# A change to a kernel

A Trainium2 kernel in Tile. Each change is traced through the code before it is run; then its result is given, and at the end why.

## The inputs

From the reference program:

~~~python
D_MODEL = 2048
BATCH = 1
SEQ = 512
DEPTH = 1
DEC_BATCH = 8
DEC_SEQ = 4
PAST_LEN = 4096
PAGE_SIZE = 128
MIX_WIDTH = D_MODEL
ATTN_WIDTH = MIX_WIDTH // 2
POOL_WIDTH = MIX_WIDTH - ATTN_WIDTH
HEAD_DIM = 64
N_HEADS_A = ATTN_WIDTH // HEAD_DIM
DILATED_CONFIGS = ((128, 1), (512, 4), (2048, 16))
MAX_WINDOW = max(w for w, _ in DILATED_CONFIGS)
BLOCK = 128
POOL_WINDOWS = (2, 4, 8, 16)
N_POOL_GROUPS = len(POOL_WINDOWS)
POOL_GROUP_DIM = POOL_WIDTH // N_POOL_GROUPS
POOL_STATE = max(POOL_WINDOWS) - 1
NUM_BUCKETS = 32
MAX_DISTANCE = MAX_WINDOW
D_FF = -(-8 * D_MODEL // (3 * 256)) * 256
IN_COLS = 3 * ATTN_WIDTH + POOL_WIDTH
EPS = 1e-6
kernel_name = "hymba_dilated_pool_decoder_step"
_drawn_inputs = setup_inputs
def setup_inputs(seed: int = 0) -> dict:
    key = jax.random.key(seed)
    ks = jax.random.split(key, 16)
    win_cache = min(MAX_WINDOW, PAST_LEN)
    nrm = jax.random.normal
    f32 = jnp.float32
    return {
        "x_prompt": nrm(ks[0], (BATCH, SEQ, D_MODEL), f32),
        "x_sample": nrm(ks[1], (DEC_BATCH, DEC_SEQ, D_MODEL), f32),
        "cache_k": nrm(ks[2], (DEPTH, DEC_BATCH, win_cache, N_HEADS_A, HEAD_DIM), f32),
        "cache_v": nrm(ks[3], (DEPTH, DEC_BATCH, win_cache, N_HEADS_A, HEAD_DIM), f32),
        "state_pool": nrm(ks[4], (DEPTH, DEC_BATCH, POOL_STATE, POOL_WIDTH), f32),
        "rel_bias": 0.5 * nrm(ks[5], (NUM_BUCKETS, N_HEADS_A), f32),
        "norm_mix": 1.0 + 0.05 * nrm(ks[6], (DEPTH, D_MODEL), f32),
        "w_in": nrm(ks[7], (DEPTH, D_MODEL, IN_COLS), f32) * D_MODEL ** -0.5,
        "w_pool": nrm(ks[8], (DEPTH, N_POOL_GROUPS, POOL_GROUP_DIM, POOL_GROUP_DIM), f32) * POOL_GROUP_DIM ** -0.5,
        "pool_scale": 1.0 + 0.05 * nrm(ks[9], (DEPTH, POOL_WIDTH), f32),
        "w_out": nrm(ks[10], (DEPTH, MIX_WIDTH, D_MODEL), f32) * MIX_WIDTH ** -0.5,
        "norm_ffn": 1.0 + 0.05 * nrm(ks[11], (DEPTH, D_MODEL), f32),
        "w_gate": nrm(ks[12], (DEPTH, D_MODEL, D_FF), f32) * D_MODEL ** -0.5,
        "w_up": nrm(ks[13], (DEPTH, D_MODEL, D_FF), f32) * D_MODEL ** -0.5,
        "w_down": nrm(ks[14], (DEPTH, D_FF, D_MODEL), f32) * D_FF ** -0.5,
        "norm_final": 1.0 + 0.05 * nrm(ks[15], (D_MODEL,), f32),
    }
def setup_inputs(seed=0):
    import zlib
    import numpy as np
    out = dict(_drawn_inputs(seed))
    spreads = {}
    factors = {}
    for name, (base, spread) in spreads.items():
        noise = np.random.default_rng([zlib.crc32(name.encode()), seed]).standard_normal(out[name].shape)
        drawn = base * np.exp(spread * noise) if base else spread * noise
        out[name] = __import__('jax').numpy.asarray(drawn.astype(out[name].dtype))
    for name, factor in factors.items():
        out[name] = (out[name] * factor).astype(out[name].dtype)
    return out
~~~

## The kernel

This version passes the check below. Parts that the changes do not touch are left out, as marked.

~~~python
import math
from collections import deque
from contextlib import ExitStack
import numpy as np
import concourse.bass as bass
import concourse.tile as tile
from concourse import mybir
F32 = mybir.dt.float32
F32R = mybir.dt.float32r
AF = mybir.ActivationFunctionType
ALU = mybir.AluOpType
AX = mybir.AxisListType
PSUM = bass.MemoryType.PSUM
DRAM = bass.MemoryType.DRAM
P = 128
DM = 2048
KT = DM // P
SEQ = 512
DB, DT = 8, 4
NS = DB * DT
TOK = SEQ + NS
HALF = TOK // 2
H, DH = 16, 64
FF = 5632
NFF = FF // P
NB = 32
WC = 2048
EPS = 1e-6
NEG = -1.0e30
CONFIGS = ((128, 1), (512, 4), (2048, 16))
POOL_W = (2, 4, 8, 16)
PST = 15
KEYS = [i for i in range(WC - 512) if i % 16 < DT] + list(range(WC - 512, WC))
NK = len(KEYS)
NJ = NK // P
NL = NK + NS
HL = NL // 2
# ... lines 38 to 45 stand in the diff
    v = np.log(np.float32(d) / np.float32(NB // 2)) / np.float32(math.log(WC / (NB // 2))) * np.float32(NB // 2)
    return min(NB // 2 + int(v), NB - 1)
def mult(d):
    return sum(1 for w, s in CONFIGS if 0 <= d <= w and d % s == 0)
def split12(x):
    m, e = np.frexp(np.float64(x))
    hi = np.ldexp(np.round(m * 4096) / 4096, e)
    return np.float32(hi), np.float32(np.float64(x) - hi)
def constants():
    c = {}
    c33 = np.zeros((NB + 1, 640), np.float32)
    for x in range(640):
        d = 511 - x
        n = mult(d)
        if n:
            c33[bucket(d), x] = 1.0
            c33[NB, x] = math.log(n)
        else:
            c33[NB, x] = NEG
    c["c33"] = c33
    boh = np.zeros((P, NL), np.float32)
    brow = np.zeros((16, NL), np.float32)
    for k in range(NL):
        for t in range(DT):
            d = WC + t - KEYS[k] if k < NK else t - (k - NK) % DT
            n = mult(d)
# ... lines 72 to 81 left out
    r = np.arange(P)
    rh, rb, rl, rt = r // 64, r // 8 % 8, r // 4 % 2, r % 4
    sel = np.zeros((16, P), np.float32)
# ... lines 85 to 89 left out
    c["delta"] = (r[:, None] // NB == np.arange(DT)[None]).astype(np.float32)
    vm = (rb[:, None, None] % 4 == np.arange(4)[None, :, None]) & (rl[:, None, None] == np.arange(P)[None, None] // 64)
    c["vmask"] = vm.astype(np.float32)
    c["sel64"] = ((rh * 32 + rb * 4 + rt)[:, None] == np.arange(64)[None]).astype(np.float32)
    c["rcnt"] = np.ascontiguousarray(np.broadcast_to(1.0 / np.arange(1, 17, dtype=np.float32), (P, 16)))
    c["ident"] = np.eye(P, dtype=np.float32)
    return c
class Stream:
    def __init__(self, nc, pool, units, width, ahead_dma, ahead_prep, held):
        self.nc, self.pool, self.units, self.width = nc, pool, units, width
        self.ahead_dma, self.ahead_prep, self.held = ahead_dma, ahead_prep, held
        self.nd = self.nh = self.np = self.nu = 0
        self.lead = 1
        self.raw, self.parts = {}, {}
    def load(self, upto):
        while self.nd < min(len(self.units), upto):
            ap = self.units[self.nd]
            t = self.pool.tile([P, self.width, P], F32, tag="raw", name="raw", bufs=self.ahead_dma)
            self.nc.sync.dma_start(t[:, :ap.shape[1]], ap)
            self.raw[self.nd] = (t, ap.shape[1])
            self.nd += 1
    def prep(self, upto):
        nc = self.nc
        bufs = self.ahead_prep + self.held + 1
        upto = min(len(self.units), upto)
        while self.np < upto:
            while self.nh < min(len(self.units), self.np + 1 + self.lead):
                self.load(self.nh + 1)
                t, n = self.raw.pop(self.nh)
                hi = self.pool.tile([P, self.width, P], F32R, tag="whi", name="whi", bufs=bufs)
                nc.scalar.activation(hi[:, :n], t[:, :n], AF.Copy)
                self.parts[self.nh] = (t, hi, n)
                self.nh += 1
            t, hi, n = self.parts[self.np]
            lo = self.pool.tile([P, self.width, P], F32R, tag="wlo", name="wlo", bufs=bufs - 1)
            nc.vector.tensor_sub(lo[:, :n], t[:, :n], hi[:, :n].bitcast(F32))
            self.parts[self.np] = (hi, lo, n)
            self.np += 1
    def next(self):
        self.prep(self.nu + 1 + self.ahead_prep)
        self.load(self.np + self.ahead_dma)
        return self.take()
    def take(self):
        r = self.parts.pop(self.nu)
        self.nu += 1
        return r
def program(ctx, tc, a):
    nc = tc.nc
    ctx.enter_context(tc.manual_schedule())
    def pool(name, side="left", **k):
        return tc.tile_pool(name=name, bufs=1, side=side, **k)
    cst = ctx.enter_context(pool("cst"))
    dr = ctx.enter_context(tc.tile_pool(name="dr", bufs=1, space=DRAM))
    pacc = ctx.enter_context(tc.tile_pool(name="pacc", bufs=1, space=PSUM))
    dma = nc.sync.dma_start
# ... lines 145 to 150 left out
    fd = dr.tile([H, 640], F32, name="fd")
    mixd = [dr.tile([P, TOK], F32, name=f"mixd{i}") for i in range(KT)]
    x1d = [dr.tile([P, TOK], F32, name=f"x1d{i}") for i in range(KT)]
    def two(t):
        return t.rearrange("p (a b) -> p a b", a=2)
    def acc_tile():
        return pacc.tile([P, 2, 512], F32, tag="acc", name="acc", bufs=2)
    def mm3(acc, wh, wl, xh, xl, i, kt, start, stop):
        for h in range(2):
            c = slice(h * HALF, (h + 1) * HALF)
            o = acc[:, h, :HALF]
            nc.tensor.matmul(o, wh[:, i, :], xh[:, kt, c], start=start, stop=False)
            nc.tensor.matmul(o, wh[:, i, :], xl[:, kt, c], start=False, stop=False)
            nc.tensor.matmul(o, wl[:, i, :], xh[:, kt, c], start=False, stop=stop)
    eps = cst.tile([P, 1], F32, name="eps")
    nc.gpsimd.memset(eps, EPS)
    first = cst.tile([P, 1], F32, name="first")
    nc.scalar.activation(first, eps, AF.Copy)
    def inv_rms_steps(pool, ssum, banks, out=None):
# ... lines 170 to 173 left out
        for k, c in enumerate(cols):
# ... lines 175 to 181 left out
        nc.vector.scalar_tensor_tensor(s, s, -0.5, v, op0=ALU.mult, op1=ALU.mult)
        nc.vector.scalar_tensor_tensor(r, s, 1.5, r, op0=ALU.add, op1=ALU.mult)
        yield
        yield
        for k, c in enumerate(cols):
            f = k * P
            w = min(P, n - f)
            o = banks[1][:, f:f + w] if f + w <= 512 else banks[0][:, :w]
            nc.tensor.matmul(o, r[:, k:k + 1].to_broadcast([P, P]), ident[:, f - c:f - c + w], start=True, stop=True)
        yield
        if out is not None:
            nc.vector.tensor_copy(out[:, :512], banks[1])
            nc.vector.tensor_copy(out[:, 512:], banks[0][:, :n - 512])
    def inv_rms(*args):
        for _ in inv_rms_steps(*args):
            pass
    UW = 4
    NU = KT // UW
    u_order = U_ORDER
    order = []
    for hp in range(8):
        order += [hp, 8 + hp, 16 + hp]
    order += [24 + ft for ft in u_order]
    col = lambda w, nt, u: w[nt][:, UW * u:UW * u + UW, :]
    units = []
    for u in range(NU):
        units += [col(a["w_in"], nt, u) for nt in order[:2]]
    for nt in order[2:]:
        units += [col(a["w_in"], nt, u) for u in range(NU)]
# ... lines 211 to 217 stand in the diff
    hp_ = pa.enter_context(pool("hp"))
    hH = hp_.tile([P, KT, TOK], F32R, name="hH")
    hL = hp_.tile([P, KT, TOK], F32R, name="hL")
    rinv = hp_.tile([P, TOK], F32, name="rinv")
    ep = pa.enter_context(pool("ep"))
    psx = ExitStack()
    pS = psx.enter_context(tc.tile_pool(name="pS", bufs=1, space=PSUM))
    qT, kT, vT, spl = {}, {}, {}, {}
    def q_out(hp, acc):
        qT[hp] = ep.tile([P, TOK], F32, name="qT", tag="tA")
        nc.vector.scalar_tensor_tensor(two(qT[hp]), acc[:, :, :HALF], DH ** -0.5, two(rinv), op0=ALU.mult, op1=ALU.mult)
    def k_out(hp, acc):
        kT[hp] = ep.tile([P, TOK], F32, name="kT", tag="tB")
        nc.vector.tensor_mul(two(kT[hp]), acc[:, :, :HALF], two(rinv))
        dma(a["k"][hp], kT[hp])
    def project(acc):
        for u in range(NU):
            wh, wl, _ = ws.next()
            for i in range(UW):
                kt = UW * u + i
                mm3(acc, wh, wl, hH, hL, i, kt, kt == 0, kt == KT - 1)
                yield
    accq, acck = acc_tile(), acc_tile()
    with pool("st", side="right") as sp:
        rb33 = sp.tile([NB + 1, H], F32, name="rb33")
# ... lines 243 to 246 left out
        f_sb = ep.tile([H, 640], F32, name="f_sb", tag="pm")
        ssum = sp.tile([P, TOK], F32, name="ssum")
        xts = [None] * KT
        def load_x(lo, hi):
            for kt in range(lo, hi):
                xts[kt] = sp.tile([P, TOK], F32, name="xt", tag="xt", bufs=KT)
                dma(xts[kt], a["xT"][kt])
        def norm_step(kt):
            x = xts[kt]
            gcol = gains[:, 0, kt:kt + 1]
            nc.scalar.activation(hH[:, kt, :], x, AF.Copy, scale=gcol)
            nc.vector.scalar_tensor_tensor(hL[:, kt, :], x, gcol, hH[:, kt, :].bitcast(F32), op0=ALU.mult,
                                           op1=ALU.subtract)
        def square_step(kt):
            if kt == 0:
                nc.scalar.activation(ssum, xts[kt], AF.Square)
            else:
                sq = sp.tile([P, TOK], F32, name="sq", tag="sq", bufs=2)
                nc.scalar.activation(sq, xts[kt], AF.Square)
                nc.vector.tensor_add(ssum, ssum, sq)
        load_x(0, 1)
        ws.load(2)
        load_x(1, 4)
        ws.load(4)
        load_x(4, 8)
        ws.lead = 0
        norm_step(0)
        ws.prep(2)
        norm_step(1)
        ws.load(6)
        load_x(8, 12)
        for u in range(NU):
            wq, wk = ws.take(), ws.take()
            for i in range(UW):
                kt = UW * u + i
# ... lines 282 to 285 left out
                if i >= 2:
                    ws.prep(2 * u + 1 + i)
                    ws.load(2 * u + 5 + i)
                if kt == 3:
                    load_x(12, KT)
                for acc, w in ((accq, wq), (acck, wk)):
                    mm3(acc, w[0], w[1], hH, hL, i, kt, kt == 0, kt == KT - 1)
# ... lines 293 to 300 left out
        ws.lead = 1
# ... lines 302 to 305 left out
        for i, _ in enumerate(project(accv)):
# ... lines 307 to 315 left out
    at = ra.enter_context(pool("at", side="right"))
# ... lines 317 to 366 left out
        for _ in range(4):
# ... lines 368 to 562 left out
        for _ in range(3):
# ... lines 564 to 626 left out
    def pool_weights(g):
        raw = wpp[g]
# ... lines 629 to 635 left out
        for _ in range(2):
# ... lines 637 to 651 left out
    def run(gen, n=10 ** 6):
        r = 0
        for _ in range(n):
            r = next(gen, -1)
            if r == -1:
                return -1
        return r or 0
# ... lines 659 to 668 left out
    def tick(lo, hi):
# ... lines 670 to 679 left out
        while samples and clock["s"] < (d - S_FROM) * S_STEPS / (S_TO - S_FROM):
            r = run(samples[0], 1)
            if r < 0:
                samples.popleft()
            elif r == 0:
                break
            clock["s"] += 1
    for hp in range(8):
        for out in (q_out, k_out, v_out):
            acc = accv
            if hp:
                acc = acc_tile()
                for _ in project(acc):
                    tick(SPAN * hp, SPAN * hp + SPAN - 2)
            if hp or out is v_out:
                out(hp, acc)
# ... lines 696 to 698 left out
        prompt.append(prompt_steps(hp))
        if hp % 2:
            samples.append(sample_steps(hp // 2))
    pool_load(u_order[0] // 2)
    state_load(u_order[0])
    dma(psc, a["pool_scale"])
    dma(rcnt, a["rcnt"])
    def to_dram(kt, m):
        dma(mixd[kt], m)
    def mix_in(kt, t):
        nc.scalar.activation(mH[:, kt], t, AF.Copy)
        nc.vector.tensor_sub(mL[:, kt], t, mH[:, kt].bitcast(F32))
    staged = deque()
    def mix_load():
        if mixes:
            kt = mixes.popleft()
            t = mx.tile([P, TOK], F32, name="mst", tag="mt", bufs=5)
            dma(t, mixd[kt])
            staged.append((kt, t))
    pb = ExitStack()
    ctx_b = ctx.enter_context(ExitStack())
    mixes = deque()
    pools = deque()
    pp = [pS, 1]
    for n, ft in enumerate(u_order):
        if n == 6:
            finish(prompt)
            while samples:
                run(samples.popleft())
            ra.close()
            psx.close()
            mx = ctx_b.enter_context(pool("mx", side="right"))
            mp = pb.enter_context(pool("mp", side="right"))
            mH = mp.tile([P, KT, TOK], F32R, name="mH")
            mL = mp.tile([P, KT, TOK], F32R, name="mL")
            pp[:] = [pb.enter_context(tc.tile_pool(name="pw", bufs=1, space=PSUM)), 2]
            mixes.extend(list(range(8)) + [8 + f for f in u_order[:4]])
            for _ in range(4):
                mix_load()
        acc = acc_tile()
        for i, _ in enumerate(project(acc)):
            tick(8 * SPAN, 8 * SPAN + 3 * KT)
            if pools and run(pools[0], 1) < 0:
                pools.popleft()
            if staged and i % 2 and (n > 6 or i > 5):
                mix_in(*staged.popleft())
                mix_load()
        if n % 2 == 0:
            pool_weights(ft // 2)
        elif n < 7:
            pool_load(u_order[n + 1] // 2)
        pools.append(u_out(ft, acc))
        run(pools[0], 1)
        if n % 2:
            pools.append(pool_out(ft // 2, pp, to_dram if n < 4 else mix_in))
    m_order = list(range(8)) + [8 + f for f in u_order]
    HK = KT // 2
    B11, B21, T2, T1, T3, T4 = range(6)
    bH = bL = None
    HF = NFF // 2
# ... lines 759 to 767 stand in the diff
            self.seq = [x for n, x in enumerate(seq) if x[0] < len(pairs) and x not in seq[:n]]
            self.np = self.nh = self.nl = 0
            self.q, self.s, self.parts, self.bank, self.cp = {}, {}, {}, {}, {}
            self.later = deque()
        def load(self, upto):
# ... lines 773 to 801 stand in the diff
                nc.vector.tensor_sub(lo, x, hi.bitcast(F32))
# ... lines 803 to 814 stand in the diff
                    x = r("a11")
                elif p == self.P2:
# ... lines 817 to 826 stand in the diff
                    x = self.q.pop((i, "s1", u))
                elif p == self.P7:
                    x = self.q.pop((i, "s3", u))
                elif p == self.P4:
                    x = self.q.pop((i, "a22", u))
                else:
                    x = new("s4")
                    nc.vector.tensor_add(x, self.q.pop((i, "a12", u)), self.s.pop((i, u)))
                hi = wpa.tile([P, UW, P], F32R, tag="whi", name="whi", bufs=5)
                nc.scalar.activation(hi, x, AF.Copy)
                self.parts[self.nh] = (x, hi)
# ... lines 838 to 872 stand in the diff
    def ff_out(wn, i, p, o):
        if p == wn.P1:
            cur[i] = (fp if i % 4 == 0 else mx).tile([P, 2, TOK], F32, name="gu", tag="h" if i % 2 == 0 else "t")
        r = cur[i]
        c = lambda x, y: r[:, x, y * HALF:(y + 1) * HALF]
        if p in (wn.P1, wn.P6, wn.P7):
            t = fp.tile([P, HALF], F32, name="cp", tag=f"cp{p}")
            nc.scalar.activation(t, o, AF.Copy)
            wn.cp[i, p] = t
        if p == wn.P2:
            nc.vector.tensor_add(c(0, 0), o, wn.cp.pop((i, wn.P1)))
        elif p == wn.P7:
            nc.vector.scalar_tensor_tensor(c(1, 1), wn.bank[i, "Z"][:, :HALF], -1.0, wn.cp.pop((i, wn.P7)),
                                           op0=ALU.mult, op1=ALU.subtract)
        elif p == wn.P4:
            nc.scalar.activation(c(1, 0), o, AF.Copy, scale=-1.0)
        elif p == wn.P3:
            nc.vector.tensor_add(c(0, 1), o, wn.cp.pop((i, wn.P6)))
            for n in range(2):
                wn.later.append(lambda n=n: nc.vector.tensor_mul(r[:, n], r[:, n], rinv2))
            if i % 2 == 0:
                wn.later.append(lambda: nc.scalar.activation(r, r, AF.Silu))
            else:
                g = cur.pop(i - 1)
                del cur[i]
                for n in range(2):
                    wn.later.append(lambda n=n: nc.vector.tensor_mul(g[:, n], g[:, n], r[:, n]))
                wn.later.append(lambda: dma(gd[i // 2], g))
    xs = {}
    nts = [nt for i in range(HK) for nt in (i, i + HK)]
    def load_x2(n):
        if n < KT:
            xs[n] = mx.tile([P, TOK], F32, name="xr", tag="mt", bufs=5)
            dma(xs[n], a["xT"][nts[n]])
    later = deque()
    def flush(n=10 ** 6):
# ... lines 909 to 915 stand in the diff
        acc = acc_tile()
        for u in range(NU):
            wh, wl, _ = ws.next()
            flush(3)
            if n == KT - 1 and u == 0:
                for w in ("a11", "a12"):
                    wn.load_unit(0, w, 0)
                    wn.load_unit(0, w, 1)
            if n == KT - 1 and u == NU - 1:
                wn.prep(2)
            for i in range(UW):
                j = UW * u + i
                if pools and run(pools[0], 1) < 0:
                    pools.popleft()
                mm3(acc, wh, wl, mH, mL, i, m_order[j], j == 0, j == KT - 1)
        if bH is None:
            assert not pools
            pa.close()
            bp = ctx_b.enter_context(pool("bp"))
            bH = [bp.tile([P, HK, HALF], F32R, name=f"bH{i}", tag=f"bH{i}") for i in range(6)]
            bL = [bp.tile([P, HK, HALF], F32R, name=f"bL{i}", tag=f"bL{i}") for i in range(6)]
            rinv2 = bp.tile([P, TOK], F32, name="rinv2")
            ssum2 = bp.tile([P, TOK], F32, name="ssum2")
        if n == KT - 1:
            wn.prep(3)
        x1 = mx.tile([P, TOK], F32, name="x1", tag="mt", bufs=5)
        nc.vector.tensor_add(two(x1), acc[:, :, :HALF], two(xs.pop(n)))
        dma(x1d[nt], x1)
        if n % 2 == 0:
            h = mx.tile([P, 2, TOK], F32, name="h", tag="h")
        later.append(lambda n=n, nt=nt, h=h, x1=x1:
                     nc.scalar.activation(h[:, n % 2], x1, AF.Copy, scale=gains[:, 1, nt:nt + 1]))
        def square(n=n, x1=x1):
            if n == 0:
                nc.scalar.activation(ssum2, x1, AF.Square)
            else:
                sq = mx.tile([P, TOK], F32, name="sq2", tag="mt", bufs=5)
                nc.scalar.activation(sq, x1, AF.Square)
                later.append(lambda: nc.vector.tensor_add(ssum2, ssum2, sq))
        later.append(square)
        if n % 2:
            t = mx.tile([P, 4, HALF], F32, name="t", tag="t")
            q = lambda i, j, h=h: h[:, i, j * HALF:(j + 1) * HALF]
            subs = [(q(0, 0), 1.0, q(0, 1)), (q(1, 1), -1.0, t[:, 0]), (q(1, 1), 1.0, q(0, 1)), (q(1, 0), -1.0, t[:, 1])]
            xs6 = [q(0, 0), q(1, 0), t[:, 1], t[:, 0], t[:, 2], t[:, 3]]
            k = n // 2
            high = lambda b, k=k, x=xs6: nc.scalar.activation(bH[b][:, k], x[b], AF.Copy)
            low = lambda b, k=k, x=xs6: nc.vector.tensor_sub(bL[b][:, k], x[b], bH[b][:, k].bitcast(F32))
            sub = lambda i, s=subs, t=t: nc.vector.scalar_tensor_tensor(t[:, i], *s[i], op0=ALU.mult, op1=ALU.subtract)
            todo = [(high, B11), (high, B21), (sub, 0), (sub, 1), (low, B11), (low, B21), (high, T2), (high, T1),
                    (low, T2), (low, T1), (sub, 2), (sub, 3), (high, T3), (high, T4), (low, T3), (low, T4)]
            later.extend([lambda f=f, x=x: f(x) for f, x in todo])
    flush(8)
    wn.prep(4)
# ... lines 970 to 976 stand in the diff
    for w in ("a11", "a12"):
        for u in range(2):
            wn.load_unit(1, w, u)
    wn.load(1)
    b22H = fp.tile([P, HK, HALF], F32R, name="b22H")
    b22L = fp.tile([P, HK, HALF], F32R, name="b22L")
    for p, n in ((wn.P1, B11), (wn.P2, B21), (wn.P6, T2), (wn.P5, T1), (wn.P7, T3), (wn.P4, T4)):
        ops[p] = (bH[n], bL[n])
    ops[wn.P3] = (b22H, b22L)
    b22 = {}
    rms = deque()
    def between(n):
        if n in (1, 2):
            flush(5)
        if n == 3:
            racc = acc_tile()
            rms.append(inv_rms_steps(fp, ssum2, (racc[:, 0], racc[:, 1]), rinv2))
        if rms and run(rms[0], 1) < 0:
            rms.popleft()
        if 1 <= n < 5:
            for k in (2 * n - 2, 2 * n - 1):
                b22[k] = mx.tile([P, HALF], F32, name="b22", tag="mt", bufs=5)
                dma(b22[k], x1d[HK + k][:, HALF:])
        if 3 <= n < 7:
            for k in (2 * n - 6, 2 * n - 5):
                gcol = gains[:, 1, HK + k:HK + k + 1]
# ... lines 1003 to 1015 stand in the diff
            return lambda: nc.vector.tensor_sub(gL[:, f], t, gH[:, f].bitcast(F32))
# ... lines 1017 to 1023 stand in the diff
            dma(t, gd[ff % HF][:, ff // HF])
            staged.append((f % UW, t, groups[-1]))
            if low:
                low()
                low = None
            if len(staged) > 2:
                low = split()
            yield
        while low or staged:
            if low:
# ... lines 1034 to 1102 stand in the diff
        nc.vector.tensor_mul(o, o, rinv3[:, None, :].to_broadcast([P, n, HALF]))
        dma(a["y"][nt:nt + n, :, h * HALF:(h + 1) * HALF].rearrange("n p c -> p n c"), o)
    for h in range(2):
        c = slice(h * HALF, (h + 1) * HALF)
        for nt in range(KT):
            if h == 0:
                last_load(nt + 3)
                last_high(nt + 2)
                last_low(nt + 1)
            o = acc4()[:, 0, :HALF]
            wh, wl = lastw[nt // 4]
            for i in range(UW):
                j = nt % 4 * UW + i
                nc.tensor.matmul(o, wh[:, j], gH[:, i, c], start=(i == 0), stop=False)
                nc.tensor.matmul(o, wh[:, j], gL[:, i, c], start=False, stop=False)
                nc.tensor.matmul(o, wl[:, j], gH[:, i, c], start=False, stop=(i == UW - 1))
            x = x2[:, nt, c]
            nc.vector.tensor_add(x, o, x)
            if squares:
                nc.vector.tensor_add(*squares.popleft())
# ... lines 1123 to 1129 stand in the diff
            if todo and nt > 1:
                todo.popleft()()
        racc = acc_tile()
        rms = inv_rms_steps(fq, ssum3[:, c], (racc[:, 0], racc[:, 1]))
        todo.extend([lambda r=rms: next(r, None)] * 4)
        todo.extend([lambda r=racc[:, 1, :HALF], h=h, nt=nt: scaled(r, h, nt, 2) for nt in range(0, KT, 2)])
    nc.vector.tensor_add(*squares.popleft())
    while todo:
        todo.popleft()()
def kernel(**inputs):
    import concourse.bacc as bacc
    from concourse.bass_utils import run_bass_kernel_spmd
    i = {k: np.asarray(v) for k, v in inputs.items()}
    con = np.ascontiguousarray
    def tiles(w):
        k, n = w.shape
        return con(w.reshape(k // P, P, n // P, P).transpose(2, 1, 0, 3))
    x = np.concatenate([i["x_prompt"][0], i["x_sample"].reshape(NS, DM)], 0)
    ins = constants()
    ins["xT"] = con(x.T.reshape(KT, P, TOK))
    ins["w_in"] = tiles(i["w_in"][0])
    wo = i["w_out"][0].reshape(KT, P, DM)
    ins["w_out"] = tiles(wo[list(range(8)) + [8 + f for f in U_ORDER]].reshape(DM, DM))
    ins["w_gate"] = tiles(i["w_gate"][0])
    ins["w_up"] = tiles(i["w_up"][0])
    ins["w_down"] = tiles(i["w_down"][0].reshape(NFF, P, DM)[F_ORDER].reshape(FF, DM))
    ins["w_pool"] = con(i["w_pool"][0].reshape(4, 2, P, 256).transpose(2, 0, 1, 3))
    ins["pool_scale"] = con(i["pool_scale"][0].reshape(8, P).T)
    g = np.stack([i["norm_mix"][0], i["norm_ffn"][0], i["norm_final"]])
# ... lines 1159 to 1163 left out
    ins["ck0"], ins["ck1"] = con(ck[..., :HL]), con(ck[..., HL:])
    cv = i["cache_v"][0][:, KEYS].reshape(DB, NJ, P, 4, 2, P)
    ins["cv"] = con(cv.transpose(3, 1, 2, 4, 0, 5)).reshape(4, NJ, P, 2, DB * P)
    outs = {"y": (KT, P, TOK), "k": (8, P, TOK), "v": (8, P, TOK), "pp": (8, P, PST), "sp": (8, P, DB, PST)}
# ... lines 1168 to 1171 left out
    with tile.TileContext(nc) as tc, ExitStack() as ctx:
        program(ctx, tc, a)
    res = run_bass_kernel_spmd(nc, [ins], core_ids=[0]).results[0]
    y = res["y"].reshape(DM, TOK).T
    k = res["k"].reshape(H * DH, TOK).T
    v = res["v"].reshape(H * DH, TOK).T
    pp = res["pp"].reshape(8 * P, PST).T
    sp = res["sp"].reshape(8 * P, DB, PST).transpose(1, 2, 0)
    return (con(y[:SEQ])[None], con(y[SEQ:]).reshape(DB, DT, DM),
            con(k[:SEQ]).reshape(1, 1, SEQ, H, DH), con(v[:SEQ]).reshape(1, 1, SEQ, H, DH), con(pp)[None, None],
            con(k[SEQ:]).reshape(1, DB, DT, H, DH), con(v[SEQ:]).reshape(1, DB, DT, H, DH), con(sp)[None])
~~~

## The check

Each version is built for the chip and then run in the instruction-level simulator with its race detector on. The run must end, and the outputs must be finite and agree with the reference within bounds. A version can fail by a data race, a semaphore race, a deadlock, NaN or inf, wrong values, a read of memory that it has not written, or a refusal by the build. The simulator fills memory that was never written with NaN and refuses most reads of bytes that still belong to an earlier tile. Tile gives a tile its slot at its first write; tiles of one tag take their slots in the order in which the code first writes them, while other ready work may be reordered; a deadlock over slots is found when the kernel is built.

## Change 1, to the kernel above

~~~diff
--- before.py
+++ after.py
@@ -38,8 +38,8 @@
 NK1 = HL - NS
 PIECE = 2048
 U_ORDER = [6, 7, 4, 5, 2, 3, 0, 1]
-CHUNK = 12
-F_ORDER = list(range(12)) + list(range(22, 34)) + list(range(12, 21)) + list(range(34, 37)) + [21] + list(range(37, 44))
+PARTS = ((False, 0, 8), (True, 8, 8), (False, 16, 4), (True, 20, 8), (False, 28, 4), (True, 32, 8), (False, 40, 4))
+F_ORDER = [22 * h + c // 2 + i for _, c, n in PARTS for h in range(2) for i in range(n // 2)]
 def bucket(d):
     if d < NB // 2:
         return max(d, 0)
@@ -211,7 +211,6 @@
     for i in range(KT // 2):
         for nt in (i, i + KT // 2):
             units += [col(a["w_out"], nt, u) for u in range(NU)]
-    chunks = [(0, CHUNK), (CHUNK, CHUNK), (2 * CHUNK, CHUNK), (3 * CHUNK, UW), (3 * CHUNK + UW, UW)]
     pa = ExitStack()
     wpa = ctx.enter_context(pool("wpa"))
     ws = Stream(nc, wpa, units, UW, 4, 2, 2)
@@ -759,9 +758,10 @@
     class Winograd:
         P1, P2, P6, P5, P7, P4, P3 = range(7)
         ORDER = (P2, P6, P5, P7, P1, P4, P3)
-        def __init__(self, pairs, raw, ops, sums, out):
-            self.pairs, self.raw, self.ops, self.sums, self.out = pairs, raw, ops, sums, out
-            seq = [(0, self.P1), (0, self.P2), (1, self.P1), (1, self.P2)]
+        def __init__(self, pairs, n_units, raw, ops, sums, out, cold):
+            self.pairs, self.nu, self.raw, self.ops, self.sums, self.out = pairs, n_units, raw, ops, sums, out
+            self.cold = cold
+            seq = [(0, self.P1), (0, self.P2), (1, self.P1), (1, self.P2)] if cold else [(0, self.P1)]
             for i in range(len(pairs)):
                 for p in self.ORDER:
                     seq.append((i + 1, p) if p == self.P1 else (i, p))
@@ -773,29 +773,30 @@
             while self.nl < min(upto, len(self.pairs)):
                 i = self.nl
                 for what in ("a11", "a12", "s1", "s3", "a22"):
-                    for u in range(2):
+                    for u in range(self.nu):
                         self.load_unit(i, what, u)
                 self.nl += 1
         def load_unit(self, i, what, u):
             if (i, what, u) in self.q:
                 return
-            pool, tag, bufs = self.raw[{(0, "a12"): "a11", (1, "a11"): "a12"}.get((i, what), what)]
+            swap = {(0, "a12"): "a11", (1, "a11"): "a12"} if self.cold else {}
+            pool, tag, bufs = self.raw[swap.get((i, what), what)]
             t = pool.tile([P, UW, P], F32, name=what, tag=tag, bufs=bufs)
-            w, n0, n1 = self.pairs[i]
+            w, n0, n1, k1, k2 = self.pairs[i]
             def part(r, c):
-                k = (HK if c == 2 else 0) + UW * u
+                k = (k2 if c == 2 else k1) + UW * u
                 return w[n1 if r == 2 else n0][:, k:k + UW, :]
             terms = {"a11": ((1, 1),), "a12": ((1, 2),), "a22": ((2, 2),), "s1": ((2, 1), (2, 2)),
                      "s3": ((2, 1), (1, 1))}[what]
             dma(t, part(*terms[0]))
-            if i:
+            if i or not self.cold:
                 for x in terms[1:]:
                     nc.gpsimd.dma_start(t, part(*x), accum_op=ALU.add)
             self.q[i, what, u] = t
         def prep(self, upto):
-            upto = min(upto, 2 * len(self.seq))
+            upto = min(upto, self.nu * len(self.seq))
             while self.np < upto:
-                while self.nh < min(2 * len(self.seq), self.np + 2) and self.ready(self.nh):
+                while self.nh < min(self.nu * len(self.seq), self.np + 2) and self.ready(self.nh):
                     self.high()
                 x, hi = self.parts[self.np]
                 lo = wpa.tile([P, UW, P], F32R, tag="wlo", name="wlo", bufs=4)
@@ -803,12 +804,12 @@
                 self.parts[self.np] = (hi, lo)
                 self.np += 1
         def ready(self, n):
-            (i, p), u = self.seq[n // 2], n % 2
+            (i, p), u = self.seq[n // self.nu], n % self.nu
             needs = {self.P1: "a11", self.P2: "a12", self.P6: "a22"}
             return p not in needs or (i, needs[p], u) in self.q
         def high(self):
             if True:
-                (i, p), u = self.seq[self.nh // 2], self.nh % 2
+                (i, p), u = self.seq[self.nh // self.nu], self.nh % self.nu
                 r = lambda what: self.q[i, what, u]
                 new = lambda tag: self.sums.tile([P, UW, P], F32, name=tag, tag=tag, bufs=2)
                 if p == self.P1:
@@ -817,10 +818,10 @@
                     x = r("a12")
                 elif p == self.P6:
                     x = self.s[i, u] = new("s2")
-                    if i == 0:
+                    if i == 0 and self.cold:
                         nc.vector.tensor_add(r("s1"), r("s1"), r("a22"))
                     nc.vector.tensor_add(x, r("s1"), r("a11"))
-                    if i == 0:
+                    if i == 0 and self.cold:
                         nc.vector.tensor_add(r("s3"), r("s3"), r("a11"))
                     del self.q[i, "a11", u]
                 elif p == self.P5:
@@ -838,35 +839,36 @@
                 self.nh += 1
         def run(self, between=None):
             for n, (i, p) in enumerate(self.seq):
-                if p == self.P1 and i != 1:
+                if p == self.P1 and not (self.cold and i == 1):
                     self.load(i + 2)
-                if (i, p) == (0, self.P4):
+                if (i, p) == (0, self.P4) and self.cold:
                     self.load(3)
                 name = {self.P2: "Y", self.P5: "Z", self.P3: "Z"}.get(p, "X")
                 start = p in (self.P1, self.P2, self.P5)
                 if start:
                     self.bank[i, name] = pC.tile([P, 512], F32, name=name, tag=name, bufs=2 if name == "X" else 1)
                 o = self.bank[i, name][:, :HALF]
-                bh, bl = self.ops(p)
-                for u in range(2):
-                    self.prep(2 * n + u + 3)
+                for u in range(self.nu):
+                    self.prep(self.nu * n + u + 3)
                     ahead = self.nh - 1
-                    if self.later and self.seq[ahead // 2][1] not in (self.P6, self.P7, self.P3):
+                    if self.later and self.seq[ahead // self.nu][1] not in (self.P6, self.P7, self.P3):
                         self.later.popleft()()
-                    wh, wl = self.parts.pop(2 * n + u)
+                    wh, wl = self.parts.pop(self.nu * n + u)
                     for j in range(UW):
                         k = UW * u + j
-                        first, last = start and k == 0, k == HK - 1
-                        nc.tensor.matmul(o, wh[:, j], bh[:, k], start=first, stop=False, skip_group_check=True)
-                        nc.tensor.matmul(o, wh[:, j], bl[:, k], start=False, stop=False, skip_group_check=True)
-                        nc.tensor.matmul(o, wl[:, j], bh[:, k], start=False, stop=last, skip_group_check=True)
+                        bh, bl = self.ops(p, k)
+                        first, last = start and k == 0, k == UW * self.nu - 1
+                        nc.tensor.matmul(o, wh[:, j], bh, start=first, stop=False, skip_group_check=True)
+                        nc.tensor.matmul(o, wh[:, j], bl, start=False, stop=False, skip_group_check=True)
+                        nc.tensor.matmul(o, wl[:, j], bh, start=False, stop=last, skip_group_check=True)
                 if between:
                     between(n)
                 self.out(self, i, p, o)
     fc = ExitStack()
+    pcx = ExitStack()
     pC = None
     gd = [dr.tile([P, 2, TOK], F32, name=f"gd{i}") for i in range(HF)]
-    pairs = [(a[w], p, p + HF) for p in range(HF) for w in ("w_gate", "w_up")]
+    pairs = [(a[w], p, p + HF, 0, HK) for p in range(HF) for w in ("w_gate", "w_up")]
     raws = {"a11": (wpa, "raw", 4)}
     ops = {}
     cur = {}
@@ -909,7 +911,7 @@
         while later and n:
             later.popleft()()
             n -= 1
-    wn = Winograd(pairs, raws, lambda p: ops[p], None, ff_out)
+    wn = Winograd(pairs, 2, raws, lambda p, k: [x[:, k] for x in ops[p]], None, ff_out, True)
     load_x2(0)
     for n, nt in enumerate(nts):
         load_x2(n + 1)
@@ -970,7 +972,7 @@
     flush(3)
     pb.close()
     fp = fc.enter_context(pool("fp", side="right"))
-    pC = fc.enter_context(tc.tile_pool(name="pC", bufs=1, space=PSUM))
+    pC = pcx.enter_context(tc.tile_pool(name="pC", bufs=1, space=PSUM))
     for w in ("a12", "s1", "s3", "a22"):
         raws[w] = (fp, w, 4)
     wn.sums = fp
@@ -1003,13 +1005,11 @@
                 nc.scalar.activation(b22H[:, k], b22[k], AF.Copy, scale=gcol)
                 nc.vector.scalar_tensor_tensor(b22L[:, k], b22[k], gcol, b22H[:, k].bitcast(F32), op0=ALU.mult,
                                                op1=ALU.subtract)
-    ws2 = Stream(nc, wpa, [a["w_down"][nt][:, k:k + UW, :] for c, n in chunks[:-1] for nt in range(KT)
-                           for k in range(c, c + n, UW)], UW, 4, 2, 2)
-    parts = {}
-    def load_g(ci):
-        c0, n = chunks[ci]
-        groups, staged = [], deque()
-        parts[ci] = groups
+    def stream(c0, n):
+        return Stream(nc, wpa, [a["w_down"][nt][:, k:k + UW, :] for nt in range(KT) for k in range(c0, c0 + n, UW)],
+                      UW, 4, 2, 2)
+    def load_g(c0, n, tags, groups):
+        staged = deque()
         def split():
             f, t, (gH, gL) = staged.popleft()
             nc.scalar.activation(gH[:, f], t, AF.Copy)
@@ -1017,7 +1017,7 @@
         low = None
         for f in range(n):
             if f % UW == 0:
-                b = 3 * (ci % 2) + f // UW
+                b = tags[f // UW]
                 groups.append(tuple(bp.tile([P, UW, TOK], F32R, name=f"g{x}{b}", tag=f"b{x}{b}") for x in "HL"))
             t = mx.tile([P, TOK], F32, name="gst", tag="mt", bufs=5)
             ff = F_ORDER[c0 + f]
@@ -1034,69 +1034,151 @@
                 low()
             low = split() if staged else None
             yield
-    g0 = load_g(0)
+    PLACE = {Winograd.P1: 0, Winograd.P2: 1, Winograd.P3: 2, Winograd.P5: 3, Winograd.P6: 4, Winograd.P7: 5,
+             Winograd.P4: 6}
+    def load_pairs(c0, out):
+        raw = {}
+        def load(j):
+            if j < UW:
+                raw[j] = [mx.tile([P, TOK], F32, name="gst", tag="mt", bufs=5) for _ in range(2)]
+                for h, t in enumerate(raw[j]):
+                    dma(t, gd[F_ORDER[c0 + j]][:, h])
+        load(0)
+        yield
+        for j in range(UW):
+            load(j + 1)
+            m0, m1 = raw.pop(j)
+            b11, b12, b21, b22 = m0[:, :HALF], m0[:, HALF:], m1[:, :HALF], m1[:, HALF:]
+            H, L = (bp.tile([P, 7, HALF], F32R, name=f"o{x}{j}", tag=f"b{x}{2 + j}") for x in "HL")
+            out.append((H, L))
+            t = mx.tile([P, 4, HALF], F32, name="to", tag="ht"[j % 2])
+            sub = lambda i, x, f, y: nc.vector.scalar_tensor_tensor(t[:, i], x, f, y, op0=ALU.mult, op1=ALU.subtract)
+            views = [(H[:, 0], L[:, 0], b11), (two_of(H[:, 1:3]), two_of(L[:, 1:3]), m1),
+                     (two_of(H[:, 3:]), two_of(L[:, 3:]), two_of(t))]
+            high = lambda i: nc.scalar.activation(views[i][0], views[i][2], AF.Copy)
+            low = lambda i: nc.vector.tensor_sub(views[i][1], views[i][2], views[i][0].bitcast(F32))
+            high(0)
+            sub(0, b11, 1.0, b12)
+            sub(1, b22, -1.0, t[:, 0])
+            yield
+            high(1)
+            sub(2, b22, 1.0, b12)
+            sub(3, b21, -1.0, t[:, 1])
+            yield
+            high(2)
+            low(0)
+            low(1)
+            yield
+            low(2)
+            yield
+    def two_of(t):
+        return t.rearrange("p a b -> p (a b)")
+    first_groups = []
+    g0 = load_g(0, PARTS[0][2], (0, 1), first_groups)
+    ws2 = stream(0, PARTS[0][2])
     N1 = len(wn.seq)
     def between1(n):
         between(n)
         if n == N1 - 2:
             ws2.load(4)
         if n >= N1 - 8:
-            run(g0, 2)
+            run(g0, 1)
     wn.run(between1)
     ws2.prep(2)
     fc.close()
     fq = ctx.enter_context(pool("fq", side="right"))
-    pac2 = ctx.enter_context(tc.tile_pool(name="pac2", bufs=1, space=PSUM))
     x2 = fq.tile([P, KT, TOK], F32, name="x2")
     ssum3 = fq.tile([P, TOK], F32, name="ssum3")
+    raws2 = {"a11": (wpa, "raw", 4)}
+    for w in ("a12", "s1", "s3", "a22"):
+        raws2[w] = (fq, w, 3)
+    def down_out(wn, i, p, o):
+        q = lambda x, y: x2[:, i + x * HK, y * HALF:(y + 1) * HALF]
+        if p in (wn.P1, wn.P2):
+            nc.vector.tensor_add(q(0, 0), o, q(0, 0))
+        elif p in (wn.P6, wn.P3):
+            nc.vector.tensor_add(q(0, 1), o, q(0, 1))
+        elif p in (wn.P5, wn.P7):
+            nc.vector.tensor_sub(q(1, 1), q(1, 1), o)
+        else:
+            nc.vector.tensor_sub(q(1, 0), q(1, 0), o)
+    LAST = PARTS[-1][1]
+    lastw, lastr = {}, {}
+    def last_load(nt):
+        if nt < KT:
+            lastr[nt] = wpa.tile([P, UW, P], F32, tag="raw", name="raw", bufs=4)
+            dma(lastr[nt], a["w_down"][nt][:, LAST:, :])
+    def last_high(nt):
+        if nt < KT:
+            if nt % 4 == 0:
+                b = 1 + nt // 4
+                lastw[nt // 4] = [bp.tile([P, 17, P], F32R, name=f"w{x}{b}", tag=f"b{x}{b}") for x in "HL"]
+            nc.scalar.activation(lastw[nt // 4][0][:, nt % 4 * UW:(nt % 4 + 1) * UW], lastr[nt], AF.Copy)
+    def last_low(nt):
+        if nt < KT:
+            h, l = (x[:, nt % 4 * UW:(nt % 4 + 1) * UW] for x in lastw[nt // 4])
+            nc.vector.tensor_sub(l, lastr.pop(nt), h.bitcast(F32))
+    def plain(n, groups, ws, steps, ahead):
+        for nt in range(KT):
+            if ws is ws2:
+                dma(x2[:, nt], x1d[nt])
+            acc = acc_tile()
+            for u in range(n // UW):
+                if ws is ws2 and nt == 0:
+                    run(g0, 10 ** 6 if u == n // UW - 1 else 2)
+                wh, wl, _ = ws.next()
+                if nt == KT - 1 and u == n // UW - 1:
+                    ahead.prep(2)
+                gH, gL = groups[u]
+                for i in range(UW):
+                    k = UW * u + i
+                    mm3(acc, wh, wl, gH, gL, i, i, k == 0, k == n - 1)
+            if nt >= KT - 2:
+                ahead.load(nt - KT + 3)
+            run(steps, 10 ** 6 if nt == KT - 1 else 2 if nt == 0 else 1)
+            if ws is ws2 and wn.later:
+                wn.later.popleft()()
+            nc.vector.tensor_add(two(x2[:, nt]), acc[:, :, :HALF], two(x2[:, nt]))
+    groups, ws = first_groups, ws2
+    for ci in range(1, len(PARTS) - 1, 2):
+        c0 = PARTS[ci][1]
+        slots = []
+        wp = Winograd([(a["w_down"], i, i + HK, c0, c0 + UW) for i in range(HK)], 1, raws2,
+                      lambda p, k, s=slots: [x[:, PLACE[p]] for x in s[k]], fq, down_out, False)
+        plain(PARTS[ci - 1][2], groups, ws, load_pairs(c0, slots), wp)
+        _, c1, n1 = PARTS[ci + 1]
+        groups, end = [], ci == len(PARTS) - 2
+        g = load_g(c1, n1, ((ci // 2) % 2,), groups)
+        ws = None if end else stream(c1, n1)
+        NS_ = len(wp.seq)
+        def between2(n, g=g, ws=ws, left=NS_):
+            left -= n + 1
+            if 4 <= n and n % 4 == 0:
+                run(g, 1)
+            if end:
+                if 1 <= left <= 3:
+                    last_load(3 - left)
+                if left < 2:
+                    last_high(1 - left)
+            elif left == 3:
+                ws.load(4)
+            elif left == 1:
+                ws.prep(1)
+        wp.run(between2)
+        run(g)
+        if end:
+            last_low(0)
+        else:
+            ws.prep(2)
+    pcx.close()
+    pac2 = ctx.enter_context(tc.tile_pool(name="pac2", bufs=1, space=PSUM))
     flip = [0]
     def acc4():
         flip[0] ^= 1
         if flip[0]:
             return pac2.tile([P, 2, 512], F32, tag="acc2", name="acc2", bufs=2)
         return acc_tile()
-    lastw, lastr = {}, {}
-    def last_load(nt):
-        if nt < KT:
-            lastr[nt] = wpa.tile([P, UW, P], F32, tag="raw", name="raw", bufs=4)
-            dma(lastr[nt], a["w_down"][nt][:, chunks[-1][0]:, :])
-    def last_high(nt):
-        if nt < KT:
-            if nt % 4 == 0:
-                b = (1, 2, 4, 5)[nt // 4]
-                lastw[nt // 4] = [bp.tile([P, 17, P], F32R, name=f"w{x}{b}", tag=f"b{x}{b}") for x in "HL"]
-            nc.scalar.activation(lastw[nt // 4][0][:, nt % 4 * UW:(nt % 4 + 1) * UW], lastr[nt], AF.Copy)
-    def last_low(nt):
-        if nt < KT:
-            h, l = (x[:, nt % 4 * UW:(nt % 4 + 1) * UW] for x in lastw[nt // 4])
-            nc.vector.tensor_sub(l, lastr.pop(nt), h.bitcast(F32))
-    for ci, (c0, n) in enumerate(chunks[:-1]):
-        groups = parts.pop(ci)
-        ahead = load_g(ci + 1)
-        for nt in range(KT):
-            if ci == 0:
-                dma(x2[:, nt], x1d[nt])
-            acc = acc4()
-            for u in range(n // UW):
-                if ci == nt == 0:
-                    run(g0, 10 ** 6 if u == n // UW - 1 else 2)
-                wh, wl, _ = ws2.next()
-                gH, gL = groups[u]
-                for i in range(UW):
-                    k = UW * u + i
-                    mm3(acc, wh, wl, gH, gL, i, i, k == 0, k == n - 1)
-            if nt > 0:
-                run(ahead, 1)
-            if ci == 0 and wn.later:
-                wn.later.popleft()()
-            nc.vector.tensor_add(two(x2[:, nt]), acc[:, :, :HALF], two(x2[:, nt]))
-            if ci == len(chunks) - 2 and nt >= KT - 3:
-                last_load(nt - KT + 3)
-                if nt == KT - 1:
-                    last_high(0)
-                    last_high(1)
-                    last_low(0)
-    (gH, gL), = parts.pop(len(chunks) - 1)
+    (gH, gL), = groups
     todo, squares = deque(), deque()
     def scaled(rinv3, h, nt, n):
         o = x2[:, nt:nt + n, h * HALF:(h + 1) * HALF]
@@ -1123,7 +1205,7 @@
             if nt == 0:
                 nc.scalar.activation(ssum3[:, c], x, AF.Square)
             else:
-                sq = fq.tile([P, HALF], F32, name="sq3", tag="sq3", bufs=2)
+                sq = mx.tile([P, HALF], F32, name="sq3", tag="mt", bufs=5)
                 nc.scalar.activation(sq, x, AF.Square)
                 squares.append((ssum3[:, c], ssum3[:, c], sq))
             nc.scalar.activation(x, x, AF.Copy, scale=gains[:, 2, nt:nt + 1])
~~~

### Trace

1. Hunks in order.
   - `PARTS` and a new `F_ORDER` replace `CHUNK`; `chunks` goes.
   - `Winograd` gains `n_units`, `cold`, K offsets `k1,k2`, and `ops(p, k)`.
   - `pC` moves from `fc` to `pcx`.
   - `load_g` takes tags.
   - `load_pairs` is new: `mx` tags "mt", "h", "t" and `bp` tags 2 to 5.
   - `between1` runs `g0` one step per product.
   - `down_out`, `plain` and the part loop are new; `fq` gains tags a12, s1, s3, a22 (3 each) and s2, s4 (2 each).
   - `pac2` opens later; `lastw` uses tags 1 to 4; `sq3` moves to tag "mt".

2. `F_ORDER`: c//2 + i runs 0-3, 4-7, 8-9, 10-13, 14-15, 16-19, 20-21, once for each h, so it permutes 0..43. For a Winograd part, `F_ORDER[c0 + j]` with j<4 is an h=0 entry below 22, so `gd[...]` is in range. Its row h pairs with w_down rows c0+j and c0+4+j, as `k1 = c0`, `k2 = c0 + UW` require.

3. Is the algebra right? t0=b11-b12, t1=-b22-t0, t2=b22-b12, t3=-b21-t1, the same as `subs`. H slots hold b11, b21, b22, t0..t3. `PLACE` gives P5 t0 (T1), P6 t1 (T2), P7 t2, P4 t3, P3 b22. X holds P1, then P1+P6, then +P7, then +P4; Z holds P5, then +P3. `down_out` adds P1 and P2 to q00, P1+P6 and P5+P3 to q01, and subtracts P5 and P1+P6+P7 from q11 and X from q10. This is what `ff_out` forms. Values agree.

4. Sequence with cold False: 56 entries; P1 of pair i stands at 5+7(i-1). `plain` calls `ahead.load(1)` at nt=14 and `load(2)` at nt=15; `ahead.prep(2)` at nt=15 highs P1, P2, P6 of pair 0, all loaded. At n=5, `load(3)` meets nh=8, so pair 0 is spent: a12 and its fellows hold pairs 1 and 2, two of three slots. whi holds at most four of five there (the stream's last plus three). Closed.

5. s1 and s3 of pair 0 now get the accumulate DMA (`if i or not self.cold`), and the vector adds are skipped by `i == 0 and self.cold`. Neither sum is doubled or missed.

6. PSUM: acc is 2x2 banks, pC is X2+Y+Z = 4 banks, eight in all. `pac2` opens after `pcx.close()`; `plain` uses only `acc_tile()`. Fits.

7. `bp` tags: g0 writes bH0 from n=302, after (43,P1) at 299, and bH1 from n=306, after (43,P2) at 302. Operands in tags 2 to 5 follow all `wn` matmuls. Later groups use tags 0, 1, 0; `lastw` tag 1 is written after part 4 is done, and tags 2 to 4 after the last `wp`. Tile sizes are 7x272, 4x544 and 17x128 words, none over 2176. Closed.

8. Tail: left=3,2,1 (n=52,53,54) load lasts 0,1,2; left=1,0 high 0 and 1; then `last_low(0)`. The final loop's nt+3, nt+2, nt+1 continue that. `sq3` in "mt" has two alive at most, out of five.

9. Space, at 4 bytes a word: wpa 26624, bp 108800, mx 19584. The new fq is 34816+2176+24576+8192 = 69760, against the old fp of 32768+8192+17408+3264+4352 = 65984. The sums are 224768 and 220992, before cst and small temporaries. The printed lines do not show cst in full, and the old sum already exceeds the 208 KiB named for trn2, so the builder's limit is not known here. This stays a minor risk.

10. Who holds `mx` tags "h" and "t" when `load_pairs` first writes them? Both have one slot (`bufs=1`). `ff_out` puts `cur[i]` in `mx` unless i % 4 == 0, so pair 42 (42 % 4 = 2) is `mx` "h" and pair 43 is `mx` "t". The last product is (43,P3); its `out` appends, after the loop's final pop: two muls of r, two muls `g[:, n], g[:, n], r[:, n]`, and `dma(gd[i // 2], g)`. Five entries remain in `wn.later`, with g in "h".

11. Are they drained before the write? Between `wn.run` and `plain` stand only `ws2.prep(2)`, closes and tile calls. In `plain` at nt=0, `run(steps, 2 if nt == 0 ...)` comes before `wn.later.popleft()()`. The first step does `load(0)`; the second reaches j=0, `t = mx.tile(..., tag="ht"[j % 2])`, which is "h", and issues `sub(0, b11, 1.0, b12)`, t's first write, on VectorE.

12. That write needs g's slot. g is still to be read and written by the muls popped at nt=2 and nt=3 and by the DMA popped at nt=4. The muls are VectorE instructions written after `sub(0)`. The Trainium skill says the VectorE queue is strict FIFO, so in written order `sub(0)` waits for a release that lies behind it: a cycle.

13. Could it be like `between`, which at n=3 asks for b22[4] and b22[5] with four of five "mt" slots held? There the blocked writer is a sync DMA and the consumers are on ScalarE and VectorE, so no queue waits on itself. Here writer and releaser share VectorE. Tag "t" is first rewritten at nt=4 (step 6), after four pops have finished r, so only "h" collides.

14. One escape exists: the muls are ready work, and a scheduler free to move them ahead of `sub(0)` would break the cycle. `tc.manual_schedule()` suggests that written order is kept, though nothing printed defines it.

15. Weighing: algebra, loads, banks and other tags close. The likely first failure is the slot cycle on `mx` tag "h" at nt=0 of the first plain part, found when the kernel is built. A scheduler free to reorder could instead let it pass.

Verdict before the run: it deadlocks (chance of passing: 36 in 100).

### Result

The version deadlocked.

~~~text
DeadlockException: Deadlock detected!
Tile to_21164 (needed by I-21166, InstTensorScalarPtr from kernel.py::1055) is waiting for a slot of tag 'h' of pool 'mx' (bufs=1); all of that tag's slots are held by gu_20503.
Tile raw_21176 (needed by I-21177, InstDMACopy from kernel.py::108) is waiting for a slot of tag 'raw' (without tag= or offset=, a tile's tag is its name) of pool 'wpa' (bufs=4); all of that tag's slots are held by raw_21093, raw_21095, raw_21097, raw_21128.
Tile acc_21238 (needed by I-21245, InstMatmult from kernel.py::162) is waiting for a slot of tag 'acc' (without tag= or offset=, a tile's tag is its name) of pool 'pacc' (bufs=2); all of that tag's slots are held by acc_21084, acc_21171.
If the tiles on a line above must be live at the same time, raise bufs= for their tag or give some of them another tag.
  line 1254, in kernel: with tile.TileContext(nc) as tc, ExitStack() as ctx:
~~~

## Trying a fix

Steps 10 to 12 found it: to_21164, needed by the InstTensorScalarPtr at line 1055, is `sub(0)`, and gu_20503, the sole tag "h" slot of `mx`, is g of pair 42. The raw and acc lines follow. The five `wn.later` entries must be written before `load_pairs` starts.

~~~diff
--- before.py
+++ after.py
@@ -1086,4 +1086,6 @@
     wn.run(between1)
     ws2.prep(2)
+    while wn.later:
+        wn.later.popleft()()
     fc.close()
     fq = ctx.enter_context(pool("fq", side="right"))
@@ -1137,6 +1139,4 @@
                 ahead.load(nt - KT + 3)
             run(steps, 10 ** 6 if nt == KT - 1 else 2 if nt == 0 else 1)
-            if ws is ws2 and wn.later:
-                wn.later.popleft()()
             nc.vector.tensor_add(two(x2[:, nt]), acc[:, :, :HALF], two(x2[:, nt]))
     groups, ws = first_groups, ws2
~~~

The four muls and the store of g need only g, r and `rinv2`, all written earlier, so both `mx` tags are released ahead of `sub(0)`. Recounted, raw, whi, wlo, "mt" and the operand tags stay within their slots in the later parts. The patch adds no tile. What remains is the sum 224768 of step 9 plus small tiles, which the build may refuse, and the rounding of the transformed product; both weigh lightly. Chance of passing: 85 in 100.

The patched version passed the check.

The run confirms that writing the five entries before `load_pairs` is enough to order the slot, and that the builder accepts the space. It shows that no other tag deadlocks at the build, though it does not confirm each number of the recount, and the patched version was not run on a chip. The patch cures the fault. It gives up spreading the four muls and the store over the first plain part. `down_out` appends nothing to `wp.later`, so that queue needs no mending.

## Why change 1 failed

Rule, from the code's written order and the builder's message: where written order is kept, as here under `tc.manual_schedule()`, the accesses that release a slot must be written before an instruction of their own engine that waits for that slot.

Before the change the closures were popped just as late, one for each `nt` from 0. After `wn.run` nothing wrote the `mx` tags "h" and "t" again: of the `mx` tags, `load_g` wrote only "mt". The change made `load_pairs` a new writer of both.

On a chip. The build stops while the instructions are being ordered, so no program exists and nothing reaches a chip.

The trace in hindsight. The forecast was right. Steps 10 to 12 hold and decided it.

The result settles step 14, which rested on a guess about `tc.manual_schedule()`: the muls were not moved ahead of `sub(0)`. Step 9 rested partly on left-out `cst` lines; the repair leaves every pool as it was and the patched version passed, so the space doubt closes for the builder. No second fault showed once the first was gone.

To carry over. When a change reuses a single-slot tag, find the old tile's last accesses, deferred closures in queues included, and check that none of them is written behind an instruction of its own engine that waits, directly or through other engines, for that slot. A release written later on another engine can be sound, as step 13 shows for `between`.
